# A change to a kernel

A Trainium2 kernel in raw Bass. Each change is traced through the code before it is run; then its result is given, and at the end why.

## The inputs

From the reference program:

~~~python
D_MODEL = 1024
BATCH = 1
SEQ = 128
DEPTH = 2
DEC_BATCH = 1
DEC_SEQ = 256
PAST_LEN = 128
F32 = jnp.float32
NEG = -1e30
GRID_W = 64
HEAD_DIM = 64
SCALE = HEAD_DIM ** -0.5
ROPE_BASE = 10000.0
EPS = 1e-6
HG_HEADS = 4
HG_DK = 64
HG_DV = 64
HG_W = HG_HEADS * HG_DK
HG_CHUNK = 16
WIN_HEADS = 6
WIN_KV = 2
WIN = 128
POOL_GROUPS = 4
POOL_GC = 64
POOL_W = POOL_GROUPS * POOL_GC
POOL_SIZES = (2, 4, 8, 16)
NA_HEADS = 4
NA_KH = 8
NA_KW = 16
NA_QW = 16
NA_SPAN = NA_QW + NA_KW
QBLK = 128
N_BRANCH = 4
BRANCH_W = (HG_W, WIN_HEADS * HEAD_DIM, POOL_W, NA_HEADS * HEAD_DIM)
MIX_W = sum(BRANCH_W)
IN_SIZES = (HG_W, HG_W, HG_W, HG_W, HG_W,
            WIN_HEADS * HEAD_DIM, WIN_KV * HEAD_DIM, WIN_KV * HEAD_DIM,
            POOL_W,
            NA_HEADS * HEAD_DIM, NA_HEADS * HEAD_DIM, NA_HEADS * HEAD_DIM)
IN_COLS = sum(IN_SIZES)
N_EXPERTS = 32
TOP_K = 4
D_EXPERT = 256
D_SHARED = 256
ROUTED_SCALE = 2.5
MOE_BLK = 128
~~~

The reference program's inputs, by name, type and shape:

~~~text
x_prompt: float32 [1, 128, 1024]
x_sample: float32 [1, 256, 1024]
cache_win_k: float32 [1, 2, 128, 2, 64]
cache_win_v: float32 [1, 2, 128, 2, 64]
cache_na_k: float32 [1, 2, 128, 4, 64]
cache_na_v: float32 [1, 2, 128, 4, 64]
state_hgrn: float32 [1, 2, 2, 4, 64, 64]
c: float32 [1, 1024]
c_ctx: float32 [1024]
w_mod: float32 [2, 1024, 6144]
b_mod: float32 [2, 6144]
norm1_g: float32 [2, 1024]
norm2_g: float32 [2, 1024]
w_in: float32 [2, 1024, 2944]
w_mgate: float32 [2, 1024, 4096]
b_mgate: float32 [2, 4096]
hg_lb: float32 [2, 2, 256]
hg_onorm: float32 [2, 64]
win_qn: float32 [2, 64]
win_kn: float32 [2, 64]
win_sink: float32 [2, 6]
pool_w: float32 [2, 4, 64, 64]
pool_scale: float32 [2, 256]
na_qn: float32 [2, 64]
na_kn: float32 [2, 64]
na_rpb: float32 [2, 4, 15, 31]
w_branch: float32 [2, 1152, 1024]
w_out: float32 [2, 1024, 1024]
w_router: float32 [2, 1024, 32]
b_router: float32 [2, 32]
w_eg: float32 [2, 32, 1024, 256]
w_eu: float32 [2, 32, 1024, 256]
w_ed: float32 [2, 32, 256, 1024]
w_sg: float32 [2, 1024, 256]
w_su: float32 [2, 1024, 256]
w_sd: float32 [2, 256, 1024]
~~~

## The kernel

This version passes the check below. Parts that the changes do not touch are left out, as marked.

~~~python
import concourse.bass as bass
from concourse import mybir
from contextlib import ExitStack
F32 = mybir.dt.float32
ALU = mybir.AluOpType
ACT = mybir.ActivationFunctionType
AX = mybir.AxisListType
P = 128
D = 1024
KC = D // P
T = 384
NT = T // P
DEPTH = 2
HD = 64
SCALE = HD ** -0.5
EPS = 1e-6
NEG = -1e30
CH = 16
TC = P // CH
NCH = T // CH
NH = 10
NE = 32
DE = 256
TOPK = 4
ROUTED_SCALE = 2.5
SLOT = KC * 512
NSLOT = 4
NBANK = 4
PADU = 416
UPOS = (8, 152, 280)
NATW = 1664
SROW = 26
SM = {}
# ... lines 34 to 38 left out
SMW = _at
CN = {}
_at = 0
for _n, _w in (("ident", 128), ("onesD", 128), ("blk64", 128), ("mask0", 128), ("mask1", 128), ("chunk", TC),
               ("first", 2 * T), ("nmask", HD), ("wmask", 2 * T), ("cos", 2 * HD), ("sin", 2 * HD),
               ("inv", 2 * PADU), ("eps", 1)):
    CN[_n] = (_at, _at + _w)
    _at += _w
CNW = _at
class Cursor:
    def __init__(self, n):
        self.n, self.at = n, 0
    def next(self):
        i = self.at
        self.at = (i + 1) % self.n
        return i
    def restart(self):
        self.at = 0
def head_place(i):
    if i < 6:
        g = i // 3
        return i % 3, 3, 0, 64 * g, 768 + 64 * g, 64 * g, 2 + i // 2, 64 * (i % 2)
    h = i - 6
    return 4 + h // 2, 6 + h // 2, 1 + h // 2, 64 * (h % 2), 1408 + 64 * h, 128 + 64 * h, 7 + h // 2, 64 * (h % 2)
BRANCH_CHUNKS = ((0, 1), (2, 3, 4), (5, 6), (7, 8))
PROJ = [[(1, 0, 128), (1, 128, 128), (1, 256, 128), (1, 384, 128)],
# ... lines 65 to 69 left out
def nat_col(c):
    if c < 1024:
        return c - 768
    return c - 1280 + 256 if c < 1920 else c - 2176 + 896
def build(nc, A, O):
    ctx = ExitStack()
    with ctx:
        def sb(name, shape):
            return ctx.enter_context(nc.sbuf_tensor(name, shape, F32))
        def sem(name):
            return ctx.enter_context(nc.semaphore(name))
        slots = [sb(f"slot{i}", [P, SLOT]) for i in range(NSLOT)]
        xT = sb("xT", [P, KC, T])
        hT = sb("hT", [P, KC, T])
        nat = sb("nat", [P, NT, NATW])
        qT = sb("qT", [P, 2, T])
        sig = [sb("sigF", [P, 2, T]), sb("sigB", [P, 2, T])]
# ... lines 87 to 98 left out
        scT = sb("scT", [P, KC, 2])
        mT = sb("mT", [P, 6, KC, 2])
        modA = sb("modA", [P, 2, KC, 2])
        rstd = sb("rstd", [P, T])
        lb = sb("lb", [P, DEPTH, 4])
        lbw = sb("lbw", [P, 8, 4])
        lbl = sb("lbl", [P, 2, 4])
        small = sb("small", [P, 64])
        sbig = sb("softmax_small", [P, 64])
        sc = sb("sc", [P, NT, NE])
        sbr = sb("sbr", [P, NT, NE + TOPK])
        rep = sb("rep", [P, NT, NE + TOPK])
        top8 = sb("top8", [P, NT, 8])
        gate = sb("gate", [P, NT, NE])
        arena = sb("arena", [P, 11600])
        used = [0]
        def new_phase():
            used[0] = 0
        def ar(*shape):
            n = 1
            for s in shape:
                n *= s
            a = arena[:, used[0]:used[0] + n]
            used[0] += n
            assert used[0] <= 11600, used[0]
            if len(shape) == 2:
                return a.rearrange("p (a b) -> p a b", b=shape[1])
            if len(shape) == 3:
                return a.rearrange("p (a b c) -> p a b c", b=shape[1], c=shape[2])
            return a
        QE, KE, QX, L, C, DD = (ar(2, T) for _ in range(6))
        S = ar(2, SROW, HD)
        kdN = ar(NT, 256)
        VX = ar(4, TC * HD)
# ... lines 133 to 152 left out
        si = [ar(DE), ar(DE)]
        aa = [ar(DE), ar(DE)]
        aT = [ar(2, P), ar(2, P)]
        acc = nat[:, :, 0:D]
        vb = [ctx.enter_context(nc.psum_tensor(f"vb{i}", [P, 512], F32)) for i in range(NBANK)]
        ab = [ctx.enter_context(nc.psum_tensor(f"ab{i}", [P, 512], F32)) for i in range(NBANK)]
        def c_(name):
            return con[:, CN[name][0]:CN[name][1]]
        def s_(name):
            return sm[:, SM[name][0]:SM[name][1]]
        ident = c_("ident")
        vfull = [sem(f"vfull{i}") for i in range(NBANK)]
        vfree = [sem(f"vfree{i}") for i in range(NBANK)]
# ... lines 166 to 213 left out
        hid_full = [sem("hid_full0"), sem("hid_full1")]
        si_ready = sem("si_ready")
        a_ready = sem("a_ready")
        at_ready = sem("at_ready")
        acc_ready = sem("acc_ready")
        y_ready = sem("y_ready")
        y_stored = sem("y_stored")
        block = ctx.enter_context(nc.Block())
        @block.sync
        def _(sp):
            sp.dma_start(con[:, :], A["con"]).then_inc(start_in, 16)
            sp.dma_start(cT[:, :, :], A["cT"]).then_inc(c_loaded, 16)
            sp.dma_start(xT[:, :, :], A["xT"]).then_inc(start_in, 16)
            cur = Cursor(NSLOT)
            def load(parts):
                s = cur.next()
                sp.wait_ge(freed[s], 1).then_inc(freed[s], -1)
                for dst, src in parts(slots[s]):
                    sp.dma_start(dst, src).then_inc(loaded[s], 32 // len(parts(slots[s])))
            with sp.Fori(0, DEPTH) as l:
                cur.restart()
                def layer(name):
                    return A[name][bass.ds(l, 1)].rearrange("l a b -> (l a) b")
                for b in range(12):
                    load(lambda s: [(s[:, :].rearrange("p (c n) -> p c n", c=KC),
                                     layer("w_mod").rearrange("(p c) n -> p c n", c=KC)[:, :, 512 * b:512 * b + 512])])
                    if b == NSLOT - 1:
                        sp.wait_ge(layer_done, 1).then_inc(layer_done, -1)
                        for dst, name in ((sm[:, :], "sm"), (kcT[:, :, :].rearrange("p a b -> p (a b)"), "kcT"),
                                          (vc[:, :], "vc"), (s0[:, :, :].rearrange("p a b -> p (a b)"), "s0"),
                                          (poolw[:, :, :].rearrange("p a b -> p (a b)"), "poolw")):
                            sp.dma_start(dst, A[name][bass.ds(l, 1)].rearrange("l p n -> (l p) n"))\
                                .then_inc(params_in, 16)
                        sp.dma_start(wr[:, :, :], A["w_router"][bass.ds(l, 1)].rearrange("l (p c) n -> (l p) c n", c=KC))\
                            .then_inc(params_in, 16)
                for b in range(6):
                    w = min(512, 2944 - 512 * b)
                    load(lambda s: [(s[:, 0:KC * w].rearrange("p (c n) -> p c n", c=KC),
                                     layer("w_in").rearrange("(p c) n -> p c n", c=KC)[:, :, 512 * b:512 * b + w])])
                for nb in range(4):
                    load(lambda s: [(s[:, 0:9 * 256].rearrange("p (c n) -> p c n", c=9),
                                     layer("w_branch").rearrange("(c p) n -> p c n", c=9)[:, :, 256 * nb:256 * nb + 256])])
                    for half in range(2):
                        load(lambda s: [(s[:, 2048 * k:2048 * (k + 1)].rearrange("p (c n) -> p c n", c=KC),
                                         layer("w_mgate").rearrange("(p c) n -> p c n", c=KC)[
                                             :, :, D * (2 * half + k) + 256 * nb:D * (2 * half + k) + 256 * nb + 256])
                                        for k in range(2)])
                for half in range(2):
                    load(lambda s: [(s[:, :].rearrange("p (c n) -> p c n", c=4),
                                     layer("w_out")[512 * half:512 * half + 512, :].rearrange("(c p) n -> p c n", c=4))])
                load(lambda s: [(s[:, :].rearrange("p (c n) -> p c n", c=KC)[:, :, DE * k:DE * k + DE],
                                 layer(w).rearrange("(p c) n -> p c n", c=KC)) for k, w in enumerate(("w_sg", "w_su"))])
                load(lambda s: [(s[:, 0:2048].rearrange("p (c n) -> p c n", c=2),
                                 layer("w_sd").rearrange("(c p) n -> p c n", c=2))])
                with sp.Fori(0, NE // 2) as j:
                    for k in range(2):
                        def expert(name):
                            return A[name][bass.ds(l * NE + 2 * j + k, 1)].rearrange("l a b -> (l a) b")
                        load(lambda s: [(s[:, :].rearrange("p (c n) -> p c n", c=KC)[:, :, DE * i:DE * i + DE],
                                         expert(w).rearrange("(p c) n -> p c n", c=KC))
                                        for i, w in enumerate(("w_eg", "w_eu"))])
                        load(lambda s: [(s[:, 0:2048].rearrange("p (c n) -> p c n", c=2),
                                         expert("w_ed").rearrange("(c p) n -> p c n", c=2))])
            sp.wait_ge(y_ready, 1).then_inc(y_ready, -1)
            sp.dma_start(O["yT"], xT[:, :, :]).then_inc(y_stored, 16)
            sp.wait_ge(y_stored, 16)
        @block.tensor
        def _(pe):
            v, a, sl = Cursor(NBANK), Cursor(NBANK), Cursor(NSLOT)
            release = []
            def mm(out, lhsT, rhs, start, stop):
                i = nc.tensor.matmul(out, lhsT, rhs, start=start, stop=stop, skip_group_check=True)
                if release:
                    i.then_inc(freed[release.pop(0)], 1)
                return i
            def group(ring, body):
                b = ring.next()
                banks, full, free = (vb, vfull, vfree) if ring is v else (ab, afull, afree)
                pe.wait_ge(free[b], 1).then_inc(free[b], -1)
                last = body(banks[b])
                last.then_inc(full[b], 1)
            def slot():
                s = sl.next()
                pe.wait_ge(loaded[s], 32).then_inc(loaded[s], -32)
                return s, slots[s]
            def flush():
                while release:
                    pe.drain().then_inc(freed[release.pop(0)], 1)
            def run(out, pairs):
                for k, (x, y) in enumerate(pairs):
                    last = mm(out, x, y, k == 0, k == len(pairs) - 1)
                return last
            def trans(bank, blocks):
                for k, x in enumerate(blocks):
                    last = nc.tensor.transpose(bank[:, P * k:P * k + P], x, ident)
                return last
            def norm():
                pe.wait_ge(sq_ready, 1).then_inc(sq_ready, -1)
                group(a, lambda o: run(o[:, 0:T], [(c_("onesD"), sq[:, c, :]) for c in range(KC)]))
                pe.wait_ge(h_ready, 1).then_inc(h_ready, -1)
            def wview(w, c=KC):
                return w[:, 0:c * (SLOT // c)].rearrange("p (c n) -> p c n", c=c)
            def job_g(k, w, t):
                b = k % 2
                pe.wait_ge(vfree[b], 1).then_inc(vfree[b], -1)
                run(vb[b][:, :], [(hT[:, c, P * t:P * t + P], wview(w)[:, c, :]) for c in range(KC)])\
                    .then_inc(hid_full[b], 1)
            def job_d(j, w):
                pe.wait_ge(a_ready, 1).then_inc(a_ready, -1)
                group(a, lambda o: trans(o, [aa[j % 2][:, P * f:P * f + P] for f in range(2)]))
                pe.wait_ge(at_ready, 1).then_inc(at_ready, -1)
                wd = w[:, 0:2048].rearrange("p (c n) -> p c n", c=2)
                for n in range(2):
                    pe.wait_ge(vfree[2 + n], 1).then_inc(vfree[2 + n], -1)
                    run(vb[2 + n][:, :], [(aT[j % 2][:, f, :], wd[:, f, 512 * n:512 * n + 512]) for f in range(2)])\
                        .then_inc(vfull[2 + n], 1)
            def experts(n):
                pend = None
                k = 0
                for _ in range(n):
                    sg, wg = slot()
                    sd = None
                    for t in range(NT):
                        job_g(k, wg, t)
                        if t == NT - 1:
                            release.append(sg)
                        if pend is not None:
                            job_d(*pend[:2])
                            if pend[2] is not None:
                                release.append(pend[2])
                        if sd is None:
                            sd, wdn = slot()
                        pend = (k, wdn, sd if t == NT - 1 else None)
                        k += 1
                job_d(*pend[:2])
                release.append(pend[2])
                flush()
            for s in range(NSLOT):
                pe.sem_inc(freed[s], 1)
            pe.wait_ge(silu_c_ready, 1).then_inc(silu_c_ready, -1)
            with pe.Fori(0, DEPTH):
                v.restart(), a.restart(), sl.restart()
# ... lines 356 to 390 left out
                            def ds(o):
                                for h2 in range(2):
                                    h = 2 * pr + h2
                                    last = mm(o[64 * h2:64 * h2 + 64, :], kdN[:, t, 64 * h:64 * h + 64], VX[:, h, :],
                                              True, True)
                                return last
# ... lines 397 to 442 left out
                        def s(o):
                            mm(o[:, 0:256], qkT[q, qc, P * t:P * t + P], qkT[q, kc, P:T], True, True)
                            return mm(o[:, 256:T], qkT[q, qc, P * t:P * t + P], kcT[q, cc, :], True, True)
# ... lines 446 to 491 left out
                def router(o):
                    for t in range(NT):
                        last = run(o[:, NE * t:NE * t + NE], [(hT[:, c, P * t:P * t + P], wr[:, c, :]) for c in range(KC)])
                    return last
                group(a, router)
                v.restart(), a.restart()
                experts(1)
                with pe.Fori(0, NE // 2):
                    v.restart(), a.restart()
                    experts(2)
                pe.wait_ge(acc_ready, 1).then_inc(acc_ready, -1)
                v.restart()
                for c in range(KC):
                    group(v, lambda o: trans(o, [acc[:, t, c:D:KC] for t in range(NT)]))
        @block.scalar
        def _(act):
            a = Cursor(NBANK)
            f = nc.scalar.activation
            def empty(body):
                b = a.next()
                act.wait_ge(afull[b], 1).then_inc(afull[b], -1)
                body(ab[b]).then_inc(afree[b], 1)
            def tell(s):
                act.drain().then_inc(s, 1)
            for b in range(NBANK):
                act.sem_inc(afree[b], 1)
            act.wait_ge(c_loaded, 16).then_inc(c_loaded, -16)
            f(scT[:, :, :], cT[:, :, :], ACT.Silu).then_inc(silu_c_ready, 1)
            with act.Fori(0, DEPTH) as l:
                a.restart()
                act.wait_ge(f_ready, 1).then_inc(f_ready, -1)
                f(lbw[:, 1:3, :], lbw[:, 1:3, :], ACT.Exp).then_inc(logf_ready, 1)
                def square():
                    act.wait_ge(x_ready, 1).then_inc(x_ready, -1)
                    f(sq[:, :, :], xT[:, :, :], ACT.Square).then_inc(sq_ready, 1)
                    empty(lambda o: f(rstd[:, :], o[:, 0:T], ACT.Sqrt, bias=c_("eps")))
                    tell(root_ready)
# ... lines 529 to 598 left out
                for nb in range(4):
                    for b in range(4):
                        for n in range(2):
                            act.wait_ge(gb_free, 1).then_inc(gb_free, -1)
                            col = b * KC + 2 * nb + n
                            empty(lambda o: f(gb[k % 2], o[:, 0:T], ACT.Sigmoid, bias=s_("bmg")[:, col:col + 1]))
                            tell(gb_ready)
                            k += 1
                square()
                empty(lambda o: f(sc[:, :, :], o[:, 0:NT * NE].rearrange("p (a b) -> p a b", b=NE), ACT.Sigmoid))
                tell(sc_ready)
                a.restart()
                def silus(j):
                    act.wait_ge(hid_full[j % 2], 1).then_inc(hid_full[j % 2], -1)
                    f(si[j % 2], vb[j % 2][:, 0:DE], ACT.Silu).then_inc(si_ready, 1)
                def transposed(j):
                    empty(lambda o: f(aT[j % 2], o[:, 0:DE].rearrange("p (a b) -> p a b", b=P), ACT.Copy))
                    tell(at_ready)
                def experts(n):
                    for j in range(NT * n + 1):
                        if j < NT * n:
                            silus(j)
                        if j > 0:
                            transposed(j - 1)
                experts(1)
                with act.Fori(0, NE // 2):
                    a.restart()
                    experts(2)
        @block.vector
        def _(dve):
            v = Cursor(NBANK)
            vec = nc.vector
            def settle():
                dve.drain()
            def tell(s):
                dve.drain().then_inc(s, 1)
            def empty(body):
                b = v.next()
                dve.wait_ge(vfull[b], 1).then_inc(vfull[b], -1)
                body(vb[b]).then_inc(vfree[b], 1)
# ... lines 639 to 643 left out
                dve.sem_inc(gb_free, 1)
            vec.memset(uT[:, :, :], 0.0)
            vec.memset(sbr[:, :, :], NEG)
            dve.wait_ge(start_in, 32).then_inc(start_in, -32)
            tell(x_ready)
            with dve.Fori(0, DEPTH) as l:
                v.restart()
                dve.wait_ge(params_in, 96).then_inc(params_in, -96)
# ... lines 652 to 696 left out
                    def padded(o):
                        vec.tensor_copy(uT[:, k, 8:8 + P], o[:, 0:P])
                        return vec.tensor_copy(uT[:, k, 152:152 + 256], o[:, P:T])
# ... lines 700 to 711 left out
                    vec.tensor_tensor_scan(flat(C), c_("first"), flat(L), 0.0, ALU.mult, ALU.add)
# ... lines 713 to 809 left out
                for c0, kb, qn, kn, nq in ((256, 640, "wqn", "wkn", 6), (896, 1152, "nqn", "nkn", 4)):
                    X = nat[:, :, c0:c0 + 512]
# ... lines 812 to 831 left out
                for t in range(NT):
                    X = nat[:, t, 256:768]
                    if t > 0:
                        R = tmp[:, 0:512]
# ... lines 836 to 847 left out
                        X = R
# ... lines 849 to 909 left out
                def residual(s):
                    for c in range(KC):
                        def add(o):
                            vec.scalar_tensor_tensor(xT[:, c, 0:P], o[:, 0:P], mT[:, s, c, 0:1], xT[:, c, 0:P],
                                                     ALU.mult, ALU.add)
                            return vec.scalar_tensor_tensor(xT[:, c, P:T], o[:, P:T], mT[:, s, c, 1:2], xT[:, c, P:T],
                                                            ALU.mult, ALU.add)
                        empty(add)
                    tell(x_ready)
# ... lines 919 to 928 left out
                for t in range(NT):
                    vec.match_replace(rep[:, t, :], top8[:, t, :], sbr[:, t, :], -3e38)
                settle()
                vec.scalar_tensor_tensor(gate[:, :, :], rep[:, :, 0:NE], -2e30, sc[:, :, :], ALU.is_lt, ALU.mult)
                settle()
                vec.reduce_sum(small[:, 48:51], gate[:, :, :], axis=AX.X)
                settle()
                vec.reciprocal(small[:, 52:55], small[:, 48:51])
                settle()
                for t in range(NT):
                    vec.tensor_scalar(gate[:, t, :], gate[:, t, :], small[:, 52 + t:53 + t], ROUTED_SCALE, ALU.mult, ALU.mult)
                settle()
                dve.wait_ge(kv_stored, 64).then_inc(kv_stored, -64)
                def weighted(j, g):
                    dve.wait_ge(si_ready, 1).then_inc(si_ready, -1)
                    vec.scalar_tensor_tensor(aa[j % 2], vb[j % 2][:, DE:2 * DE], g, si[j % 2], ALU.mult, ALU.mult)\
                        .then_inc(vfree[j % 2], 1)
                    tell(a_ready)
                def summed(t, first):
                    for n in range(2):
                        dst = acc[:, t, 512 * n:512 * n + 512]
                        dve.wait_ge(vfull[2 + n], 1).then_inc(vfull[2 + n], -1)
                        if first:
                            i = vec.tensor_copy(dst, vb[2 + n][:, :])
                        else:
                            i = vec.tensor_tensor(dst, vb[2 + n][:, :], dst, ALU.add)
                        i.then_inc(vfree[2 + n], 1)
                def experts(n, gate_of, first):
                    for j in range(NT * n + 1):
                        if j < NT * n:
                            weighted(j, gate_of(j // NT, j % NT))
                        if j > 0:
                            summed((j - 1) % NT, first)
                    settle()
                experts(1, lambda e, t: 1.0, True)
                with dve.Fori(0, NE // 2) as j:
                    v.restart()
                    experts(2, lambda e, t: gate[:, t, bass.ds(2 * j + e, 1)], False)
                v.restart()
                tell(acc_ready)
                residual(5)
                tell(layer_done)
            tell(y_ready)
            dve.wait_ge(fin_stored, 16).then_inc(fin_stored, -16)
_OUTS = [("yT", (P, KC, T)), ("wk", (DEPTH, P, 128)), ("wv", (DEPTH, P, 128)), ("nk", (DEPTH, P, 256)),
         ("nv", (DEPTH, P, 256)), ("fin", (DEPTH, P, 256))]
def constants():
    import numpy as np
    con = np.zeros((P, CNW), np.float32)
    def put(name, x):
        con[:, CN[name][0]:CN[name][1]] = np.asarray(x, np.float32).reshape(P, -1)
# ... lines 980 to 997 left out
    inv = (10000.0 ** (-np.arange(16) / 16)).astype(np.float32)
    cos = np.zeros((256, 4, 16), np.float32)
    sin = np.zeros((256, 4, 16), np.float32)
    for half, pos in enumerate((t // 64, t % 64)):
# ... lines 1002 to 1006 left out
    cnt = np.zeros((4, PADU), np.float32)
# ... lines 1008 to 1013 left out
        both[64 * (g % 2):64 * (g % 2) + 64, g // 2] = cnt[g]
    put("inv", both)
    put("eps", np.full((P, 1), EPS))
    return con
def kernel(**inputs):
    import numpy as np
    import concourse.bacc as bacc
    from concourse.bass_utils import run_bass_kernel_spmd as run
    a = {k: np.asarray(v) for k, v in inputs.items()}
    L_ = DEPTH
    def pc(x):
        return x.reshape(x.shape[:-1] + (P, KC))
    def cp(x):
        return np.swapaxes(x.reshape(x.shape[:-1] + (-1, P)), -1, -2)
    def rows(x):
        return np.broadcast_to(x[:, None, :], (L_, P, x.shape[-1]))
    x = np.concatenate([a["x_prompt"][0], a["x_sample"][0]], axis=0)
    h = {"con": constants(),
         "xT": np.transpose(pc(x), (1, 2, 0)),
         "cT": np.stack([pc(a["c_ctx"]), pc(a["c"][0])], axis=-1)}
    wm = a["w_mod"].reshape(L_, D, 6, P, KC)
    h["w_mod"] = np.swapaxes(wm, -1, -2).reshape(L_, D, 6 * D)
    bm = a["b_mod"].reshape(L_, 6, P, KC).transpose(0, 2, 1, 3)
    sink = np.concatenate([a["win_sink"], np.full((L_, 4), NEG, np.float32)], axis=1)
    h["sm"] = np.concatenate([
        pc(a["norm1_g"]), pc(a["norm2_g"]),
        np.repeat(bm.reshape(L_, P, 48), 2, axis=-1),
        cp(a["b_mgate"]),
        np.tile(a["hg_onorm"], (1, 2))[:, :, None],
        cp(a["pool_scale"]),
        rows(a["b_router"]), rows(a["win_qn"]), rows(a["win_kn"]), rows(a["na_qn"]), rows(a["na_kn"]), rows(sink),
        np.broadcast_to(cp(a["hg_lb"]).transpose(2, 0, 1, 3).reshape(1, P, 8), (L_, P, 8)),
    ], axis=2)
    kw = a["cache_win_k"][0].transpose(0, 2, 3, 1).reshape(L_, P, P)
    kn = a["cache_na_k"][0].transpose(0, 2, 3, 1).reshape(L_, 2, P, P).transpose(0, 2, 1, 3).reshape(L_, P, 256)
    h["kcT"] = np.concatenate([kw, kn], axis=2)
    h["vc"] = np.concatenate([a["cache_win_v"][0].reshape(L_, P, P), a["cache_na_v"][0].reshape(L_, P, 256)], axis=2)
    h["s0"] = a["state_hgrn"][0].reshape(L_, 2, 2, 2, HD, HD).transpose(0, 3, 4, 1, 2, 5).reshape(L_, P, 256)
    h["poolw"] = a["pool_w"].reshape(L_, 2, 2, HD, HD).transpose(0, 2, 3, 1, 4).reshape(L_, P, P)
    h["rpb"] = a["na_rpb"][:, :, ::-1, ::-1].reshape(L_, 4, 465)
    for k in ("w_in", "w_mgate", "w_branch", "w_out", "w_router", "w_sg", "w_su", "w_sd"):
        h[k] = a[k]
    for k in ("w_eg", "w_eu", "w_ed"):
        h[k] = a[k].reshape((L_ * NE,) + a[k].shape[2:])
    nc = bacc.Bacc("TRN2", target_bir_lowering=False, num_devices=1)
    arrays, A, O = {}, {}, {}
    for k, arr in h.items():
        arr = np.ascontiguousarray(arr)
        arrays["in_" + k] = arr
        A[k] = nc.dram_tensor("in_" + k, arr.shape, mybir.dt.from_np(arr.dtype), kind="ExternalInput").ap()
    for k, shape in _OUTS:
        O[k] = nc.dram_tensor("out_" + k, shape, F32, kind="ExternalOutput").ap()
    build(nc, A, O)
    r = run(nc, [arrays], core_ids=[0]).results[0]
    o = {k: r["out_" + k] for k, _ in _OUTS}
    y = np.transpose(o["yT"], (2, 0, 1)).reshape(T, D)
    fin = o["fin"].reshape(L_, 2, HD, 2, 2, HD).transpose(0, 3, 4, 1, 2, 5).reshape(1, L_, 2, 4, HD, HD)
    return (y[None, 0:P], y[None, P:T],
            o["wk"].reshape(1, L_, P, 2, HD), o["wv"].reshape(1, L_, P, 2, HD),
            o["nk"].reshape(1, L_, P, 4, HD), o["nv"].reshape(1, L_, P, 4, HD), fin)
~~~

## The check

Each version is built for the chip and then run in the instruction-level simulator with its race detector on. The run must end, and the outputs must be finite and agree with the reference within bounds. A version can fail by a data race, a semaphore race, a deadlock, NaN or inf, wrong values, a read of memory that it has not written, or a refusal by the build. The simulator fills memory that was never written with NaN and refuses most reads of bytes that still belong to an earlier tile.

## Change 1, to the kernel above

~~~diff
--- before.py
+++ after.py
@@ -25,6 +25,10 @@
 ROUTED_SCALE = 2.5
 SLOT = KC * 512
 NSLOT = 4
+NJ = 48
+FAR = 1 << 20
+U32 = mybir.dt.uint32
+I32 = mybir.dt.int32
 NBANK = 4
 PADU = 416
 UPOS = (8, 152, 280)
@@ -41,7 +45,8 @@
 _at = 0
 for _n, _w in (("ident", 128), ("onesD", 128), ("blk64", 128), ("mask0", 128), ("mask1", 128), ("chunk", TC),
                ("first", 2 * T), ("nmask", HD), ("wmask", 2 * T), ("cos", 2 * HD), ("sin", 2 * HD),
-               ("inv", 2 * PADU), ("eps", 1)):
+               ("inv", 2 * PADU), ("eps", 1),
+               ("before", P), ("ones", P), ("jobs", NJ), ("token", NT)):
     CN[_n] = (_at, _at + _w)
     _at += _w
 CNW = _at
@@ -99,18 +104,43 @@
         scT = sb("scT", [P, KC, 2])
         mT = sb("mT", [P, 6, KC, 2])
         modA = sb("modA", [P, 2, KC, 2])
-        rstd = sb("rstd", [P, T])
+        rstd = sig[1][:, 0, :]
         lb = sb("lb", [P, DEPTH, 4])
         lbw = sb("lbw", [P, 8, 4])
         lbl = sb("lbl", [P, 2, 4])
         small = sb("small", [P, 64])
         sbig = sb("softmax_small", [P, 64])
-        sc = sb("sc", [P, NT, NE])
+        lease = [0]
+        def moe(*shape):
+            n = shape[0] * (shape[1] if len(shape) > 1 else 1)
+            x = sig[0][:, :, :].rearrange("p a b -> p (a b)")[:, lease[0]:lease[0] + n]
+            lease[0] += n
+            assert lease[0] <= 2 * T
+            return x if len(shape) == 1 else x.rearrange("p (a b) -> p a b", b=shape[1])
+        sc = moe(NT, NE)
         sbr = sb("sbr", [P, NT, NE + TOPK])
-        rep = sb("rep", [P, NT, NE + TOPK])
-        top8 = sb("top8", [P, NT, 8])
-        gate = sb("gate", [P, NT, NE])
-        arena = sb("arena", [P, 11600])
+        rep = moe(NT, NE + TOPK)
+        top8 = moe(NT, 8)
+        gate = moe(NT, NE)
+        def ib(name, shape, dt):
+            return ctx.enter_context(nc.sbuf_tensor(name, shape, dt))
+        chosen = moe(NT, NE)
+        place = moe(NT, NE)
+        nblk = moe(NE)
+        incl = moe(NE)
+        first_job = moe(NE)
+        top_place = moe(NT, 8)
+        place_u = ib("place_u", [P, NT * TOPK], U32)
+        entry = ib("entry", [P, NT, TOPK, 2], F32)
+        empty_table = ib("empty_table", [P, NJ, 2], F32)
+        table = ib("table", [P, NJ, 2], F32)
+        job_expert = ib("job_expert", [1, NJ], I32)
+        job_count = ib("job_count", [1, 2], I32)
+        picked = [ib(f"picked{i}", [P, 2], F32) for i in range(2)]
+        table_d = nc.dram_tensor("job_table", [P * NJ, 2], F32, kind="Internal").ap()
+        h2_d = nc.dram_tensor("h2_rows", [T, D], F32, kind="Internal").ap()
+        sum_d = nc.dram_tensor("expert_sums", [T, D], F32, kind="Internal").ap()
+        arena = sb("arena", [P, 11520])
         used = [0]
         def new_phase():
             used[0] = 0
@@ -120,7 +150,7 @@
                 n *= s
             a = arena[:, used[0]:used[0] + n]
             used[0] += n
-            assert used[0] <= 11600, used[0]
+            assert used[0] <= 11520, used[0]
             if len(shape) == 2:
                 return a.rearrange("p (a b) -> p a b", b=shape[1])
             if len(shape) == 3:
@@ -153,6 +183,12 @@
         si = [ar(DE), ar(DE)]
         aa = [ar(DE), ar(DE)]
         aT = [ar(2, P), ar(2, P)]
+        hN = ar(NT, D)
+        XG = [ar(D), ar(D)]
+        XT = [ar(KC, P), ar(KC, P)]
+        Y = [ar(D), ar(D)]
+        cmp = arena[0:1, 8704:8704 + NJ * NE].rearrange("p (a b) -> p a b", b=NE)
+        eq = ar(NT * TOPK * NE)
         acc = nat[:, :, 0:D]
         vb = [ctx.enter_context(nc.psum_tensor(f"vb{i}", [P, 512], F32)) for i in range(NBANK)]
         ab = [ctx.enter_context(nc.psum_tensor(f"ab{i}", [P, 512], F32)) for i in range(NBANK)]
@@ -216,9 +252,31 @@
         a_ready = sem("a_ready")
         at_ready = sem("at_ready")
         acc_ready = sem("acc_ready")
+        chosen_ready = sem("chosen_ready")
+        hn_ready = sem("h2_rows_evacuated")
+        h2_stored = sem("h2_stored")
+        table_cleared = sem("table_cleared")
+        entries_ready = sem("entries_ready")
+        entries_out = sem("entries_out")
+        table_in = sem("table_in")
+        jobs_sp, jobs_pool, jobs_pe, jobs_act = (sem(f"job_list_ready_{e}") for e in ("sp", "pool", "pe", "act"))
+        shared_ready = sem("shared_ready")
+        shared_stored = sem("shared_stored")
+        rows_out = sem("rows_gathered")
+        sums_out = sem("sums_added")
+        xg_ready = sem("xg_ready")
+        picked_ready = sem("picked_ready")
+        xg_free = sem("xg_free")
+        xt_ready = sem("xt_ready")
+        yj_ready = sem("job_output_ready")
+        yj_free = sem("job_output_free")
+        routed_done = sem("routed_done")
+        acc_in = sem("acc_in")
         y_ready = sem("y_ready")
         y_stored = sem("y_stored")
         block = ctx.enter_context(nc.Block())
+        def job_pairs(eng):
+            return eng.value_load(job_count[0:1, 0:1], min_val=1, max_val=NJ // 2 - 1)
         @block.sync
         def _(sp):
             sp.dma_start(con[:, :], A["con"]).then_inc(start_in, 16)
@@ -265,10 +323,12 @@
                                  layer(w).rearrange("(p c) n -> p c n", c=KC)) for k, w in enumerate(("w_sg", "w_su"))])
                 load(lambda s: [(s[:, 0:2048].rearrange("p (c n) -> p c n", c=2),
                                  layer("w_sd").rearrange("(c p) n -> p c n", c=2))])
-                with sp.Fori(0, NE // 2) as j:
+                sp.wait_ge(jobs_sp, 1).then_inc(jobs_sp, -1)
+                with sp.Fori(0, job_pairs(sp)) as j:
                     for k in range(2):
+                        e = sp.value_load(job_expert[0:1, bass.ds(2 * j + k, 1)], min_val=0, max_val=NE - 1)
                         def expert(name):
-                            return A[name][bass.ds(l * NE + 2 * j + k, 1)].rearrange("l a b -> (l a) b")
+                            return A[name][bass.ds(l * NE + e, 1)].rearrange("l a b -> (l a) b")
                         load(lambda s: [(s[:, :].rearrange("p (c n) -> p c n", c=KC)[:, :, DE * i:DE * i + DE],
                                          expert(w).rearrange("(p c) n -> p c n", c=KC))
                                         for i, w in enumerate(("w_eg", "w_eu"))])
@@ -277,6 +337,44 @@
             sp.wait_ge(y_ready, 1).then_inc(y_ready, -1)
             sp.dma_start(O["yT"], xT[:, :, :]).then_inc(y_stored, 16)
             sp.wait_ge(y_stored, 16)
+        @block.gpsimd
+        def _(pool):
+            def gather(j, b):
+                pool.wait_ge(xg_free, 1).then_inc(xg_free, -1)
+                nc.gpsimd.tensor_copy(picked[b][:, :], table[:, bass.ds(j, 1), :].rearrange("p a b -> p (a b)"))
+                pool.drain().then_inc(picked_ready, 1)
+                pool.indirect_dma_start(XG[b], None, h2_d, bass.IndirectOffsetOnAxis(ap=picked[b][:, 0:1].bitcast(U32), axis=0),
+                                        bounds_check=T - 1, oob_is_err=False).then_inc(rows_out, 16)
+                pool.drain().then_inc(xg_ready, 1)
+            def add(b):
+                pool.wait_ge(yj_ready, 1).then_inc(yj_ready, -1)
+                pool.indirect_dma_start(sum_d, bass.IndirectOffsetOnAxis(ap=picked[b][:, 0:1].bitcast(U32), axis=0), Y[b], None,
+                                        bounds_check=T - 1, oob_is_err=False, compute_op=ALU.add).then_inc(sums_out, 16)
+                pool.drain().then_inc(yj_free, 1)
+            with pool.Fori(0, DEPTH):
+                pool.wait_ge(table_cleared, 16).then_inc(table_cleared, -16)
+                pool.wait_ge(entries_ready, 1).then_inc(entries_ready, -1)
+                for t in range(NT):
+                    for k in range(TOPK):
+                        pool.indirect_dma_start(table_d, bass.IndirectOffsetOnAxis(
+                            ap=place_u[:, TOPK * t + k:TOPK * t + k + 1], axis=0), entry[:, t, k, :], None)\
+                            .then_inc(entries_out, 16)
+                pool.drain()
+                pool.dma_start(table[:, :, :], table_d.rearrange("(p j) w -> p j w", j=NJ)).then_inc(table_in, 16)
+                pool.drain()
+                pool.wait_ge(h2_stored, 16).then_inc(h2_stored, -16)
+                for b in range(2):
+                    nc.gpsimd.memset(XG[b], 0.0)
+                pool.drain()
+                pool.wait_ge(jobs_pool, 1).then_inc(jobs_pool, -1)
+                gather(0, 0)
+                pool.wait_ge(shared_stored, 16).then_inc(shared_stored, -16)
+                with pool.Fori(0, job_pairs(pool)) as j:
+                    gather(2 * j + 1, 1)
+                    add(0)
+                    gather(2 * j + 2, 0)
+                    add(1)
+                pool.drain().then_inc(routed_done, 1)
         @block.tensor
         def _(pe):
             v, a, sl = Cursor(NBANK), Cursor(NBANK), Cursor(NSLOT)
@@ -313,41 +411,23 @@
                 pe.wait_ge(h_ready, 1).then_inc(h_ready, -1)
             def wview(w, c=KC):
                 return w[:, 0:c * (SLOT // c)].rearrange("p (c n) -> p c n", c=c)
-            def job_g(k, w, t):
-                b = k % 2
+            def up(b, x, w):
                 pe.wait_ge(vfree[b], 1).then_inc(vfree[b], -1)
-                run(vb[b][:, :], [(hT[:, c, P * t:P * t + P], wview(w)[:, c, :]) for c in range(KC)])\
-                    .then_inc(hid_full[b], 1)
-            def job_d(j, w):
+                run(vb[b][:, :], [(x(c), wview(w)[:, c, :]) for c in range(KC)]).then_inc(hid_full[b], 1)
+            def hidden(b):
                 pe.wait_ge(a_ready, 1).then_inc(a_ready, -1)
-                group(a, lambda o: trans(o, [aa[j % 2][:, P * f:P * f + P] for f in range(2)]))
+                group(a, lambda o: trans(o, [aa[b][:, P * f:P * f + P] for f in range(2)]))
+            def down(b, w):
                 pe.wait_ge(at_ready, 1).then_inc(at_ready, -1)
                 wd = w[:, 0:2048].rearrange("p (c n) -> p c n", c=2)
                 for n in range(2):
                     pe.wait_ge(vfree[2 + n], 1).then_inc(vfree[2 + n], -1)
-                    run(vb[2 + n][:, :], [(aT[j % 2][:, f, :], wd[:, f, 512 * n:512 * n + 512]) for f in range(2)])\
+                    run(vb[2 + n][:, :], [(aT[b][:, f, :], wd[:, f, 512 * n:512 * n + 512]) for f in range(2)])\
                         .then_inc(vfull[2 + n], 1)
-            def experts(n):
-                pend = None
-                k = 0
-                for _ in range(n):
-                    sg, wg = slot()
-                    sd = None
-                    for t in range(NT):
-                        job_g(k, wg, t)
-                        if t == NT - 1:
-                            release.append(sg)
-                        if pend is not None:
-                            job_d(*pend[:2])
-                            if pend[2] is not None:
-                                release.append(pend[2])
-                        if sd is None:
-                            sd, wdn = slot()
-                        pend = (k, wdn, sd if t == NT - 1 else None)
-                        k += 1
-                job_d(*pend[:2])
-                release.append(pend[2])
-                flush()
+            def turned(b):
+                pe.wait_ge(xg_ready, 1).then_inc(xg_ready, -1)
+                for g in range(2):
+                    group(a, lambda o: trans(o, [XG[b][:, P * c:P * c + P] for c in range(4 * g, 4 * g + 4)]))
             for s in range(NSLOT):
                 pe.sem_inc(freed[s], 1)
             pe.wait_ge(silu_c_ready, 1).then_inc(silu_c_ready, -1)
@@ -494,12 +574,55 @@
                         last = run(o[:, NE * t:NE * t + NE], [(hT[:, c, P * t:P * t + P], wr[:, c, :]) for c in range(KC)])
                     return last
                 group(a, router)
+                pe.wait_ge(chosen_ready, 1).then_inc(chosen_ready, -1)
+                def places(o):
+                    for t in range(NT):
+                        run(o[:, NE * t:NE * t + NE],
+                            [(c_("ones"), chosen[:, u, :]) for u in range(t)] + [(c_("before"), chosen[:, t, :])])
+                    return run(o[:, NE * NT:NE * NT + NE], [(c_("ones"), chosen[:, u, :]) for u in range(NT)])
+                group(v, places)
+                for t in range(NT):
+                    for g in range(2):
+                        group(a, lambda o: trans(o, [hT[:, c, P * t:P * t + P] for c in range(4 * g, 4 * g + 4)]))
                 v.restart(), a.restart()
-                experts(1)
-                with pe.Fori(0, NE // 2):
-                    v.restart(), a.restart()
-                    experts(2)
-                pe.wait_ge(acc_ready, 1).then_inc(acc_ready, -1)
+                (sg, wg), (sd, wd_) = slot(), slot()
+                up(0, lambda c: hT[:, c, 0:P], wg)
+                for t in range(1, NT):
+                    up(t % 2, lambda c: hT[:, c, P * t:P * t + P], wg)
+                    if t == NT - 1:
+                        release.append(sg)
+                    hidden((t - 1) % 2)
+                    down((t - 1) % 2, wd_)
+                hidden((NT - 1) % 2)
+                down((NT - 1) % 2, wd_)
+                release.append(sd)
+                flush()
+                pe.wait_ge(jobs_pe, 1).then_inc(jobs_pe, -1)
+                a.restart()
+                turned(0)
+                with pe.Fori(0, job_pairs(pe)):
+                    a.restart()
+                    pe.wait_ge(xt_ready, 1).then_inc(xt_ready, -1)
+                    sg0, w = slot()
+                    up(0, lambda c: XT[0][:, c, :], w)
+                    release.append(sg0)
+                    turned(1)
+                    hidden(0)
+                    sd0, wd0 = slot()
+                    pe.wait_ge(xt_ready, 1).then_inc(xt_ready, -1)
+                    sg1, w = slot()
+                    up(1, lambda c: XT[1][:, c, :], w)
+                    release.append(sg1)
+                    down(0, wd0)
+                    release.append(sd0)
+                    turned(0)
+                    hidden(1)
+                    sd1, wd1 = slot()
+                    down(1, wd1)
+                    release.append(sd1)
+                    flush()
+                pe.wait_ge(xt_ready, 1).then_inc(xt_ready, -1)
+                pe.wait_ge(acc_in, 16).then_inc(acc_in, -16)
                 v.restart()
                 for c in range(KC):
                     group(v, lambda o: trans(o, [acc[:, t, c:D:KC] for t in range(NT)]))
@@ -520,6 +643,8 @@
             with act.Fori(0, DEPTH) as l:
                 a.restart()
                 act.wait_ge(f_ready, 1).then_inc(f_ready, -1)
+                act.dma_start(table_d.rearrange("(p j) w -> p (j w)", j=NJ), empty_table[:, :, :].rearrange("p a b -> p (a b)"))\
+                    .then_inc(table_cleared, 16)
                 f(lbw[:, 1:3, :], lbw[:, 1:3, :], ACT.Exp).then_inc(logf_ready, 1)
                 def square():
                     act.wait_ge(x_ready, 1).then_inc(x_ready, -1)
@@ -608,22 +733,43 @@
                 empty(lambda o: f(sc[:, :, :], o[:, 0:NT * NE].rearrange("p (a b) -> p a b", b=NE), ACT.Sigmoid))
                 tell(sc_ready)
                 a.restart()
-                def silus(j):
-                    act.wait_ge(hid_full[j % 2], 1).then_inc(hid_full[j % 2], -1)
-                    f(si[j % 2], vb[j % 2][:, 0:DE], ACT.Silu).then_inc(si_ready, 1)
-                def transposed(j):
-                    empty(lambda o: f(aT[j % 2], o[:, 0:DE].rearrange("p (a b) -> p a b", b=P), ACT.Copy))
+                for t in range(NT):
+                    for g in range(2):
+                        empty(lambda o: f(hN[:, t, 512 * g:512 * g + 512], o[:, :], ACT.Copy))
+                act.drain()
+                act.dma_start(h2_d.rearrange("(t p) n -> p t n", p=P), hN[:, :, :]).then_inc(h2_stored, 16)
+                a.restart()
+                def silus(b):
+                    act.wait_ge(hid_full[b], 1).then_inc(hid_full[b], -1)
+                    f(si[b], vb[b][:, 0:DE], ACT.Silu).then_inc(si_ready, 1)
+                def transposed(b):
+                    empty(lambda o: f(aT[b], o[:, 0:DE].rearrange("p (a b) -> p a b", b=P), ACT.Copy))
                     tell(at_ready)
-                def experts(n):
-                    for j in range(NT * n + 1):
-                        if j < NT * n:
-                            silus(j)
-                        if j > 0:
-                            transposed(j - 1)
-                experts(1)
-                with act.Fori(0, NE // 2):
+                def turned(b):
+                    for g in range(2):
+                        empty(lambda o: f(XT[b][:, 4 * g:4 * g + 4, :], o[:, :].rearrange("p (a b) -> p a b", b=P), ACT.Copy))
+                    act.drain().then_inc(xt_ready, 1)
+                    tell(xg_free)
+                silus(0)
+                for t in range(1, NT):
+                    silus(t % 2)
+                    transposed((t - 1) % 2)
+                transposed((NT - 1) % 2)
+                act.wait_ge(shared_ready, 1).then_inc(shared_ready, -1)
+                act.dma_start(sum_d.rearrange("(t p) n -> p t n", p=P), acc).then_inc(shared_stored, 16)
+                act.wait_ge(jobs_act, 1).then_inc(jobs_act, -1)
+                a.restart()
+                turned(0)
+                with act.Fori(0, job_pairs(act)):
                     a.restart()
-                    experts(2)
+                    silus(0)
+                    turned(1)
+                    transposed(0)
+                    silus(1)
+                    turned(0)
+                    transposed(1)
+                act.wait_ge(routed_done, 1).then_inc(routed_done, -1)
+                act.dma_start(acc, sum_d.rearrange("(t p) n -> p t n", p=P)).then_inc(acc_in, 16)
         @block.vector
         def _(dve):
             v = Cursor(NBANK)
@@ -644,7 +790,14 @@
                 dve.sem_inc(gb_free, 1)
             vec.memset(uT[:, :, :], 0.0)
             vec.memset(sbr[:, :, :], NEG)
+            vec.memset(empty_table[:, :, 0].bitcast(I32), FAR)
+            vec.memset(empty_table[:, :, 1], 0.0)
+            for b in range(2):
+                dve.sem_inc(xg_free, 1)
+                dve.sem_inc(yj_free, 1)
             dve.wait_ge(start_in, 32).then_inc(start_in, -32)
+            for t in range(NT):
+                vec.tensor_copy(entry[:, t, :, 0].bitcast(U32), c_("token")[:, t:t + 1].to_broadcast([P, TOPK]))
             tell(x_ready)
             with dve.Fori(0, DEPTH) as l:
                 v.restart()
@@ -929,6 +1082,8 @@
                 for t in range(NT):
                     vec.match_replace(rep[:, t, :], top8[:, t, :], sbr[:, t, :], -3e38)
                 settle()
+                vec.tensor_scalar(chosen[:, :, :], rep[:, :, 0:NE], -2e30, None, ALU.is_lt)
+                tell(chosen_ready)
                 vec.scalar_tensor_tensor(gate[:, :, :], rep[:, :, 0:NE], -2e30, sc[:, :, :], ALU.is_lt, ALU.mult)
                 settle()
                 vec.reduce_sum(small[:, 48:51], gate[:, :, :], axis=AX.X)
@@ -937,35 +1092,87 @@
                 settle()
                 for t in range(NT):
                     vec.tensor_scalar(gate[:, t, :], gate[:, t, :], small[:, 52 + t:53 + t], ROUTED_SCALE, ALU.mult, ALU.mult)
-                settle()
+                b = v.next()
+                dve.wait_ge(vfull[b], 1).then_inc(vfull[b], -1)
+                cnt = vb[b][:, NT * NE:NT * NE + NE]
+                pos = vb[b][:, 0:NT * NE].rearrange("p (a b) -> p a b", b=NE)
+                vec.tensor_scalar(nblk[:, :], cnt, 1.0, None, ALU.is_ge)
+                vec.tensor_scalar(place[:, :, :], pos, float(P), 1.0 - P * NJ, ALU.is_ge, ALU.mult)
+                vec.tensor_scalar(rep[:, :, 0:NE], pos, 2.0 * P, 1.0 - P * NJ, ALU.is_ge, ALU.mult)
+                settle()
+                for k in (1, 2):
+                    vec.scalar_tensor_tensor(nblk[:, :], cnt, k * P + 1.0, nblk[:, :], ALU.is_ge, ALU.add)
+                    settle()
+                vec.tensor_tensor_scan(incl[:, :], c_("ones")[:, 0:NE], nblk[:, :], 0.0, ALU.mult, ALU.add)
+                vec.tensor_tensor(place[:, :, :], place[:, :, :], rep[:, :, 0:NE], ALU.add)
+                settle()
+                vec.scalar_tensor_tensor(place[:, :, :], pos, float(NJ), place[:, :, :], ALU.mult, ALU.add)
+                vec.scalar_tensor_tensor(first_job[:, :], incl[:, :], 1.0, nblk[:, :], ALU.add, ALU.subtract)
+                settle()
+                dve.sem_inc(vfree[b], 1)
+                vec.tensor_tensor(place[:, :, :], place[:, :, :], first_job[:, :].unsqueeze(1).to_broadcast([P, NT, NE]),
+                                  ALU.add)
+                settle()
+                vec.tensor_tensor(place[:, :, :], place[:, :, :], chosen[:, :, :], ALU.mult)
+                settle()
+                for t in range(NT):
+                    vec.max(top_place[:, t, :], place[:, t, :])
+                settle()
+                vec.tensor_scalar(place_u[:, :].rearrange("p (a b) -> p a b", b=TOPK), top_place[:, :, 0:TOPK], -1.0, None,
+                                  ALU.add)
+                for t in range(NT):
+                    e3 = eq[:, TOPK * NE * t:TOPK * NE * (t + 1)].rearrange("p (a b) -> p a b", b=NE)
+                    vec.tensor_tensor(e3, place[:, t, :].unsqueeze(1).to_broadcast([P, TOPK, NE]),
+                                      top_place[:, t, 0:TOPK].unsqueeze(2).to_broadcast([P, TOPK, NE]), ALU.is_equal)
+                settle()
+                for t in range(NT):
+                    e3 = eq[:, TOPK * NE * t:TOPK * NE * (t + 1)].rearrange("p (a b) -> p a b", b=NE)
+                    vec.tensor_tensor(e3, e3, gate[:, t, :].unsqueeze(1).to_broadcast([P, TOPK, NE]), ALU.mult)
+                settle()
+                vec.reduce_sum(entry[:, :, :, 1], eq.rearrange("p (t a b) -> p t a b", a=TOPK, b=NE), axis=AX.X)
+                tell(entries_ready)
+                vec.tensor_tensor(cmp, incl[0:1, :].unsqueeze(1).to_broadcast([1, NJ, NE]),
+                                  c_("jobs")[0:1, :].unsqueeze(2).to_broadcast([1, NJ, NE]), ALU.is_le)
+                settle()
+                vec.reduce_sum(small[0:1, 0:NJ], cmp, axis=AX.X)
+                settle()
+                vec.tensor_scalar(job_expert[:, :], small[0:1, 0:NJ], NE - 1.0, None, ALU.min)
+                vec.tensor_scalar(sbig[0:1, 0:NJ // 2], c_("jobs")[0:1, 0:NJ:2], incl[0:1, NE - 1:NE], None, ALU.is_lt)
+                settle()
+                vec.reduce_sum(sbig[0:1, 60:61], sbig[0:1, 0:NJ // 2], axis=AX.X)
+                settle()
+                vec.tensor_copy(job_count[:, 0:1], sbig[0:1, 60:61])
+                tell(jobs_sp)
+                tell(jobs_pool)
+                tell(jobs_pe)
+                tell(jobs_act)
                 dve.wait_ge(kv_stored, 64).then_inc(kv_stored, -64)
-                def weighted(j, g):
+                def weighted(b, g):
                     dve.wait_ge(si_ready, 1).then_inc(si_ready, -1)
-                    vec.scalar_tensor_tensor(aa[j % 2], vb[j % 2][:, DE:2 * DE], g, si[j % 2], ALU.mult, ALU.mult)\
-                        .then_inc(vfree[j % 2], 1)
+                    vec.scalar_tensor_tensor(aa[b], vb[b][:, DE:2 * DE], g, si[b], ALU.mult, ALU.mult)\
+                        .then_inc(vfree[b], 1)
                     tell(a_ready)
-                def summed(t, first):
+                def out_rows(dst):
                     for n in range(2):
-                        dst = acc[:, t, 512 * n:512 * n + 512]
                         dve.wait_ge(vfull[2 + n], 1).then_inc(vfull[2 + n], -1)
-                        if first:
-                            i = vec.tensor_copy(dst, vb[2 + n][:, :])
-                        else:
-                            i = vec.tensor_tensor(dst, vb[2 + n][:, :], dst, ALU.add)
-                        i.then_inc(vfree[2 + n], 1)
-                def experts(n, gate_of, first):
-                    for j in range(NT * n + 1):
-                        if j < NT * n:
-                            weighted(j, gate_of(j // NT, j % NT))
-                        if j > 0:
-                            summed((j - 1) % NT, first)
-                    settle()
-                experts(1, lambda e, t: 1.0, True)
-                with dve.Fori(0, NE // 2) as j:
-                    v.restart()
-                    experts(2, lambda e, t: gate[:, t, bass.ds(2 * j + e, 1)], False)
+                        vec.tensor_copy(dst[:, 512 * n:512 * n + 512], vb[2 + n][:, :]).then_inc(vfree[2 + n], 1)
+                weighted(0, 1.0)
+                for t in range(1, NT):
+                    weighted(t % 2, 1.0)
+                    out_rows(acc[:, t - 1, :])
+                out_rows(acc[:, NT - 1, :])
+                tell(shared_ready)
+                with dve.Fori(0, job_pairs(dve)):
+                    dve.wait_ge(picked_ready, 1).then_inc(picked_ready, -1)
+                    weighted(0, picked[0][:, 1:2])
+                    dve.wait_ge(picked_ready, 1).then_inc(picked_ready, -1)
+                    weighted(1, picked[1][:, 1:2])
+                    for b in range(2):
+                        dve.wait_ge(yj_free, 1).then_inc(yj_free, -1)
+                        out_rows(Y[b])
+                        tell(yj_ready)
+                dve.wait_ge(picked_ready, 1).then_inc(picked_ready, -1)
                 v.restart()
-                tell(acc_ready)
                 residual(5)
                 tell(layer_done)
             tell(y_ready)
@@ -1014,6 +1221,10 @@
         both[64 * (g % 2):64 * (g % 2) + 64, g // 2] = cnt[g]
     put("inv", both)
     put("eps", np.full((P, 1), EPS))
+    put("before", i[:, None] < i[None])
+    put("ones", np.ones((P, P)))
+    put("jobs", np.broadcast_to(np.arange(NJ), (P, NJ)))
+    put("token", i[:, None] + P * np.arange(NT)[None])
     return con
 def kernel(**inputs):
     import numpy as np
~~~

### Trace

1. The hunks in order.
   - Constants: NJ=48, FAR, and con columns `before`, `ones`, `jobs`, `token`.
   - Buffers: `rstd` moves onto `sig[1]`. The router tiles `sc`, `rep`, `top8` and `gate` become `moe` leases of `sig[0]`. New SBUF tiles are `place_u`, `entry`, `empty_table`, `table`, `job_expert`, `job_count`, `picked`. New DRAM tensors are `table_d`, `h2_d`, `sum_d`. The arena shrinks to 11520 and gains hN, XG, XT, Y, cmp, eq.
   - Semaphores: about 25 new ones, among them `entries_out`, `table_in`, `rows_out`, `sums_out`.
   - SP: expert loads use `job_expert`, with a trip count from `job_count`.
   - Pool: a new program with scatters, a table load, gathers and accumulating adds.
   - PE: shared expert, place matmuls, h2 transposes, job pairs.
   - ACT: table clear, h2 store, sum store and reload, job work.
   - DVE: place arithmetic, job list, job outputs into `Y`.
   - Host: four constants filled.

2. Space. Freed floats: rstd 384, sc 96, rep 108, top8 24, gate 96, arena 80, which is 788 floats or 3152 bytes. Added: con 128+128+48+3=307 floats (1228 bytes), place_u 48, entry 96, empty_table 384, table 384, job_expert 192, job_count 8, picked 16, which is 2356 bytes in all. Before padding the total falls. The lease is 96+108+24+96+96+96+32+32+32+24=636, within 768. The space check closes.

3. Arena layout. si, aa and aT take 1536 floats. If the phase starts at 0, hN is 1536–4608, XG to 6656, XT to 8704, Y to 10752, eq to 11136, under 11520. `cmp` at 8704 for 1536 floats starts exactly where Y starts, which agrees with a start at 0. DVE reduces `cmp` before it writes Y on the same engine, with `settle()` between. This closes.

4. Is the place arithmetic right? For position p in an expert, block b=p//128, `place` = p·48 + b·(1−6144) + first_job. With p=0 that is the first job, 1-based. With p=130, b=1: 6240−6143+first = 97+first, which is row 2 (96) plus the next job. Subtracting 1 gives the table row. Unchosen entries become 0 and chosen ones are at least 1, so the top four are the chosen ones. Each expert has at most 384 rows, so nblk needs thresholds 1, 129, 257, as coded. Jobs total at most 12+32=44, so pairs are at most 22 and `gather(2j+2)` reaches at most 44, inside 48. The values close.

5. Handshake counts for n pairs. `xg_free` starts at 2. Pool takes 2n+1 and ACT returns 2n+1 through `turned`. `xt_ready`: ACT gives 2n+1, and PE takes 2n inside and one after the loop. `picked_ready`: Pool gives 2n+1, and DVE takes 2n plus one after. `yj_free` starts at 2, with 2n taken and 2n given. `a` uses per trip: PE turned 2, hidden 1, turned 2, hidden 1, and ACT matches with 2, 1, 2, 1 in the same order. No deadlock appears here.

6. Which waits order the Pool DMAs? The scatters are `pool.indirect_dma_start(table_d, ...).then_inc(entries_out, 16)`, twelve of them, 192 counts per layer. The next lines are `pool.drain()` and `pool.dma_start(table[:, :, :], table_d...)...then_inc(table_in, 16)`. A search of the printed lines finds no `wait_ge(entries_out`, no `wait_ge(table_in`, no `wait_ge(rows_out` and no `wait_ge(sums_out`; all four semaphores are new, so left-out lines, unchanged by this diff, cannot hold one.
   Is the drain enough? The Trainium skill's DMA page says that two DMAs on the same engine or queue are not ordered, that a later one can read stale data, and that the ordering available is the completion semaphore at its full count. The PSUM page says a drain waits for the engine to go idle, while the transfers run on the SDMA engines. So the drain may cover only Pool's own instructions and not the bytes still in flight. If so, the table load reads `table_d` rows that scatters may still be writing, and nothing orders the two.

7. Following the same gap on the first gather. `gather(0, 0)` runs `tensor_copy(picked[0], table[:, 0, :])`. The writer of `table` is the load counted on `table_in`, for which there is no `wait_ge`. The intervening `wait_ge(h2_stored, 16)` and `wait_ge(jobs_pool, 1)` concern other producers: ACT's h2 store and DVE's job list. If the drain does not cover that DMA write, the Pool read of `table` is unordered with it. It could then also meet bytes not yet written, but the access pair itself would be a race.

8. Then XG. The gather DMA writes XG[0] and counts on `rows_out`; the signal to PE is `pool.drain().then_inc(xg_ready, 1)`. PE waits for `xg_ready` in `turned(0)` and transposes XG[0]. The signal comes from the drain and not from the DMA, so PE's read is unordered with the DMA's write if the drain does not await it.

9. Then the adds. Middle trip: `add(0)` reads Y[0] and accumulates into `sum_d`, then a drain raises `yj_free`. If the drain does not await the DMA, DVE may rewrite Y[0] while the DMA reads it. `add(1)` may carry the same token as `add(0)`, since each token has four experts, and the DMA page warns that overlapping accumulates lose writes without a semaphore wait. At the end `routed_done` also comes from a drain, and if that does not await the adds, ACT then loads `sum_d` into `acc` with adds possibly pending.

10. The other new DMAs by contrast: the table clear counts on `table_cleared`, waited by Pool at 16; the h2 store on `h2_stored`; the shared sums on `shared_stored`, waited before any add; the reload on `acc_in`, waited by PE. Those are closed properly, which sets off the four with no `wait_ge`.

11. Remaining places, briefly. `rstd` over `sig[1]` and the leases over `sig[0]` depend on hgrn lines left out; no judgement. `dve.sem_inc(vfree[b], 1)` follows a `settle()` after the last reads of `cnt` and `pos`, so it closes. Weights for a job are read from `picked[b]` before `yj_ready`, and Pool overwrites `picked[b]` only after waiting for that, so it closes on the DVE side. Indirect DMA from Pool is the permitted path.

12. Weighing. Every operand examined looks legal, so a build refusal is not expected, and the handshake counts balance. The explicit completion waits are missing on every schedule, first at the scatter into `table_d` against the load of `table`, then at `table`, XG, Y and `sum_d`. A race detector should report one of these before wrong values reach an output. The only escape would be a drain that also awaits Pool's DMAs, which the Trainium skill does not say. The forecast is a data race.

Verdict before the run: it fails with a data race (chance of passing: 8 in 100).

### Result

The version deadlocked.

~~~text
DeadlockException: Deadlock detected!
simulate(): machine quiescent with 5 timeline(s) still parked — deadlock:
  Core 0: PE waits for DVE, DVE waits for ACT, ACT waits for PE.
  The program has branches, so an instruction said to be still to come may never run.
  Core 0: PE is stuck at I-2411 (EventSemaphore, just before kernel.py:406): a_ready (Sem171) is 0 and must be >= 1. DVE I-4180 (Drain, just before kernel.py:1152) would add 1, but comes 2 instructions after I-4178, where DVE is stuck; 4 more instructions would add to it.
  Core 0: DVE is stuck at I-4178 (EventSemaphore, just before kernel.py:1152): si_ready (Sem170) is 0 and must be >= 1. ACT I-3082 (Activation, kernel.py:744) would add 1, but comes 8 instructions after I-3075, where ACT is stuck; 4 more instructions would add to it.
  Core 0: ACT is stuck at I-3075 (EventSemaphore, just before kernel.py:738): afull0 (Sem108) is 0 and must be >= 1. PE I-940 (Matmult, kernel.py:383) adds 1 on each pass of its loop, and PE is stuck in that loop at I-2411; 28 more instructions would add to it.
  Core 0: PL is stuck at I-448 (EventSemaphore, just before kernel.py:367): h2_stored (Sem176) is 0 and must be >= 16. ACT I-3080 (DMACopy, kernel.py:740) would add 16, but comes 5 instructions after I-3075, where ACT is stuck.
  Core 0: SP is stuck at I-382 (EventSemaphore, just before kernel.py:290): slot_freed0 (Sem120) is 0 and must be >= 1. PE I-569 (Matmult, kernel.py:383) adds 1 on each pass of its loop, and PE is stuck in that loop at I-2411; 9 more instructions would add to it.
~~~

## Trying a fix

ACT is stuck on `afull0` in the `hN` loop. I-3080, the h2 store, is five instructions on, so two `empty` calls and a drain remain: this is the fifth call, bank 0 again. PE runs its six `group(a, ...)` transposes straight after `group(a, router)` and restarts `a` afterwards; ACT restarts it before the loop, a line the change kept ahead of its new loop. ACT therefore takes 0,1,2,3,0,1 against PE's shifted order, which fills bank 0 once. PE then waits for `a_ready`, DVE for `si_ready`. Both rings must restart after the transposes: dropping ACT's early restart suffices, since its later one matches PE's. The other printed `a` uses agree. Steps 6 to 9 already found missing DMA completion waits behind this point; those are added too.

~~~diff
--- before.py
+++ after.py
@@ -346,4 +346,5 @@
                 pool.indirect_dma_start(XG[b], None, h2_d, bass.IndirectOffsetOnAxis(ap=picked[b][:, 0:1].bitcast(U32), axis=0),
                                         bounds_check=T - 1, oob_is_err=False).then_inc(rows_out, 16)
+                pool.wait_ge(rows_out, 16).then_inc(rows_out, -16)
                 pool.drain().then_inc(xg_ready, 1)
             def add(b):
@@ -351,4 +352,5 @@
                 pool.indirect_dma_start(sum_d, bass.IndirectOffsetOnAxis(ap=picked[b][:, 0:1].bitcast(U32), axis=0), Y[b], None,
                                         bounds_check=T - 1, oob_is_err=False, compute_op=ALU.add).then_inc(sums_out, 16)
+                pool.wait_ge(sums_out, 16).then_inc(sums_out, -16)
                 pool.drain().then_inc(yj_free, 1)
             with pool.Fori(0, DEPTH):
@@ -361,5 +363,7 @@
                             .then_inc(entries_out, 16)
                 pool.drain()
+                pool.wait_ge(entries_out, 16 * NT * TOPK).then_inc(entries_out, -16 * NT * TOPK)
                 pool.dma_start(table[:, :, :], table_d.rearrange("(p j) w -> p j w", j=NJ)).then_inc(table_in, 16)
+                pool.wait_ge(table_in, 16).then_inc(table_in, -16)
                 pool.drain()
                 pool.wait_ge(h2_stored, 16).then_inc(h2_stored, -16)
@@ -733,5 +737,4 @@
                 empty(lambda o: f(sc[:, :, :], o[:, 0:NT * NE].rearrange("p (a b) -> p a b", b=NE), ACT.Sigmoid))
                 tell(sc_ready)
-                a.restart()
                 for t in range(NT):
                     for g in range(2):
~~~

Both `a` cursors now run on from the router through six transposes and restart together, so each `afull` wait meets its bank. The new waits take 192 for twelve scatters and 16 for each other DMA, and each subtracts what it took, so layer two starts from zero. They order `table`, `XG`, `Y`, `picked` and `sum_d`. The remaining risk lies in passes never reached yet: the left-out readers of `sig` in layer two, and the integer bits copied through fp32 tiles. Chance of passing: 72 in 100.

The patched version stopped with an error in the simulator.

~~~text
RuntimeError: Attempt to update semaphore #179 entries_out but it's being used by a software dma
~~~

### A second try, on top of the first

The `afull0` deadlock is not what stopped this run, but the first patch brought a new fault. Its line `pool.wait_ge(entries_out, 16 * NT * TOPK).then_inc(entries_out, -16 * NT * TOPK)` subtracts from a semaphore that Pool's scatters, software DMAs, count on; the simulator refuses that update. `table_in`, `rows_out` and `sums_out` were given the same subtraction and would likely meet the same refusal. Without it a fixed count would hold in the first pass only, and the gathers and adds per layer vary with `job_count`. The failing version never waited on the four: it had `pool.drain()` after every DMA. Its deadlock report shows Pool past the scatters, the `table` load and both drains, at `h2_stored`, with no race reported. So steps 6 to 9 were not confirmed, and the four added waits go; the ring repair stays.

~~~diff
--- before.py
+++ after.py
@@ -346,5 +346,4 @@
                 pool.indirect_dma_start(XG[b], None, h2_d, bass.IndirectOffsetOnAxis(ap=picked[b][:, 0:1].bitcast(U32), axis=0),
                                         bounds_check=T - 1, oob_is_err=False).then_inc(rows_out, 16)
-                pool.wait_ge(rows_out, 16).then_inc(rows_out, -16)
                 pool.drain().then_inc(xg_ready, 1)
             def add(b):
@@ -352,5 +351,4 @@
                 pool.indirect_dma_start(sum_d, bass.IndirectOffsetOnAxis(ap=picked[b][:, 0:1].bitcast(U32), axis=0), Y[b], None,
                                         bounds_check=T - 1, oob_is_err=False, compute_op=ALU.add).then_inc(sums_out, 16)
-                pool.wait_ge(sums_out, 16).then_inc(sums_out, -16)
                 pool.drain().then_inc(yj_free, 1)
             with pool.Fori(0, DEPTH):
@@ -363,7 +361,5 @@
                             .then_inc(entries_out, 16)
                 pool.drain()
-                pool.wait_ge(entries_out, 16 * NT * TOPK).then_inc(entries_out, -16 * NT * TOPK)
                 pool.dma_start(table[:, :, :], table_d.rearrange("(p j) w -> p j w", j=NJ)).then_inc(table_in, 16)
-                pool.wait_ge(table_in, 16).then_inc(table_in, -16)
                 pool.drain()
                 pool.wait_ge(h2_stored, 16).then_inc(h2_stored, -16)
~~~

No instruction subtracts from the four Pool DMA semaphores any more, so this refusal cannot return, and the `a` rings of PE and ACT stay in step through the six transposes. What remains is whether `pool.drain()` orders the gathers and adds as it seemed to order the scatters and the `table` load. That earlier silence of the race detector is evidence, not proof, for `XG`, `Y` and `sum_d`, which no run has reached. Chance of passing: 73 in 100.

The patched version passed the check.

The run confirms the ring repair: against the failing version, the patched version differs only by ACT's early `a.restart()`. That cures the deadlock, adds no waits and gives up nothing of the change; no other ring use printed needs mending. It does not show that `pool.drain()` awaits Pool's transfers, and it was not run on a chip. "`pool.drain()` after every DMA" is false: one drain follows all twelve scatters. Nor did all four of the first try's waits lie "behind this point": in the failing run Pool had already passed the scatters and the `table` load.

## Why change 1 failed

The deciding rule comes from the code: PE and ACT each walk ring `a` with their own build-time `Cursor`, so both must name the same bank at each matching use, as they do when both restart between the same two uses. Before the change they did: no use of the ring stood between `group(a, router)` and PE's restart, nor between ACT's `sc` copy and its own. A chip would hang as well, since these are real semaphore waits.

The first try's fault has its own rule, from its message: the simulator refuses a wait's subtraction (`then_inc` with a negative amount) from a semaphore while it is being used by a software DMA.

The trace in hindsight. Step 5 went wrong: "No deadlock appears here." It matched ring uses inside the job loop, where the count is right, but no step compared where each engine restarts `a` around the new transposes. That mismatch was visible in printed lines; only how far the cursor had moved by then rests on left-out ones. Step 12's "the handshake counts balance" inherits the gap: six fills meet six empties, but not bank by bank, since PE fills bank 0 once and ACT takes it twice.

Steps 6 to 9 named DMA semaphores for which there is no `wait_ge`. The patched version still has no `wait_ge` on any of the four and passed, so Step 12's "A race detector should report one of these" is refuted for this check; the run does not show why. The verdict of a data race named the wrong failure. The Trainium skill's DMA page names the completion semaphore as the ordering that a kernel author has, and a read after an earlier write is not ordered even within one ring. Whether the drains close that hazard on a chip was not tried.

To carry over. When a change adds bank-ring uses near a cursor restart, list uses and restarts for producer and consumer in order, and check that each fill and its matching empty name the same bank.
